# A change to a kernel

A Trainium2 kernel in raw Bass. Each change is traced through the code before it is run; then its result is given, and at the end why.

## The inputs

From the reference program:

~~~python
D_MODEL = 2048
BATCH = 1
SEQ = 256
DEPTH = 1
DEC_BATCH = 8
DEC_SEQ = 1
PAST_LEN = 2048
PAGE_SIZE = 128
S5_WIDTH = D_MODEL // 2
S5_GROUP = 16
S5_GROUPS = S5_WIDTH // S5_GROUP
S5_STATE = 64
HG_WIDTH = D_MODEL // 2
HG_HEAD_DIM = 128
HG_HEADS = HG_WIDTH // HG_HEAD_DIM
HG_CHUNK = 64
SPLIT_SIZES = (S5_WIDTH, HG_WIDTH, HG_WIDTH, HG_WIDTH, HG_WIDTH, D_MODEL, D_MODEL)
IN_COLS = sum(SPLIT_SIZES)
SPLIT_POINTS = tuple(np.cumsum(SPLIT_SIZES)[:-1].tolist())
N_GROUPS = 4
EXPERTS_PER_GROUP = 8
N_EXPERTS = N_GROUPS * EXPERTS_PER_GROUP
TOP_K = 2
D_EXPERT = 256
PLE_DIM = 256
DEEPNORM_ALPHA = (2 * DEPTH) ** 0.25
DEEPNORM_BETA = (8 * DEPTH) ** -0.25
LN_EPS = 1e-5
RMS_EPS = 1e-6
DT_MIN = 1e-3
DT_MAX = 1e-1
kernel_name = "s5_hgrn2_gated_parallel_hiermoe_decoder_step"
F32 = jnp.float32
~~~

The reference program's inputs, by name, type and shape:

~~~text
x_prompt: float32 [1, 256, 2048]
x_sample: float32 [8, 1, 2048]
p_prompt: float32 [1, 1, 256, 256]
p_sample: float32 [1, 8, 1, 256]
state_s5_re: float32 [1, 8, 64, 64]
state_s5_im: float32 [1, 8, 64, 64]
state_hgrn: float32 [1, 8, 8, 128, 128]
w_in: float32 [1, 2048, 9216]
s5_lambda_re: float32 [1, 64, 64]
s5_lambda_im: float32 [1, 64, 64]
s5_log_dt: float32 [1, 64]
s5_b_re: float32 [1, 64, 64, 16]
s5_b_im: float32 [1, 64, 64, 16]
s5_c_re: float32 [1, 64, 16, 64]
s5_c_im: float32 [1, 64, 16, 64]
s5_d: float32 [1, 1024]
s5_w_glu: float32 [1, 1024, 1024]
hg_lower_bounds: float32 [1, 1024]
hg_norm_gain: float32 [1, 128]
w_branch_a: float32 [1, 1024, 2048]
w_branch_b: float32 [1, 1024, 2048]
w_out: float32 [1, 2048, 2048]
ln1_gain: float32 [1, 2048]
ln1_bias: float32 [1, 2048]
w_group_router: float32 [1, 2048, 4]
b_group_router: float32 [1, 4]
w_expert_router: float32 [1, 2048, 32]
b_expert_router: float32 [1, 32]
w_exp_gate: float32 [1, 32, 2048, 256]
w_exp_up: float32 [1, 32, 2048, 256]
w_exp_down: float32 [1, 32, 256, 2048]
w_ple_proj: float32 [1, 256, 2048]
w_ple_gate: float32 [1, 2048, 2048]
ln2_gain: float32 [1, 2048]
ln2_bias: float32 [1, 2048]
~~~

## The kernel

This version passes the check below. Parts that the changes do not touch are left out, as marked.

~~~python
from contextlib import ExitStack
import numpy as np
import concourse.bass as bass
from concourse import mybir
F32 = mybir.dt.float32
F32R = mybir.dt.float32r
I32 = mybir.dt.int32
U32 = mybir.dt.uint32
ALU = mybir.AluOpType
ACT = mybir.ActivationFunctionType
AX_X = mybir.AxisListType.X
P = 128
D = 2048
KD = D // P
T = 256
NB = 8
NT = T + NB
HALF = 128
W = 1024
KW = W // P
NST = 32
# ... lines 22 to 70 left out
def build(nc, t, outs):
# ... lines 72 to 76 left out
    ZSZ = KW * NT * 4
# ... lines 78 to 80 left out
    R_AR = R_HI + RH * 8192
    assert R_AR + 59776 <= end
    used_const = [R_CONST]
    def at(name, off, shape, dt=F32):
        return nc.alloc_sbuf_tensor_at(name, shape, dt, offset=off)
    def const(name, shape, dt=F32):
        size = 4
        for s in shape[1:]:
            size *= s
        off = used_const[0]
        used_const[0] = off + (size + 31) // 32 * 32
        assert used_const[0] <= R_XT, name
        return at(name, off, shape, dt)
    ident = const("ident", [P, 128])
    lowtri = const("lowtri", [P, 128])
    iota = const("iota", [P, 128])
    ones = const("ones", [P, 128])
    small = const("small", [P, 16])
    maskJ, maskC, maskB, maskQ = small[:, 0:4], small[:, 4:6], small[:, 6:8], small[:, 8:16]
    router_at = used_const[0]
    used_const[0] += 2048
    masks_at = used_const[0]
    masks = const("masks", [P, 8, 128])
    dskip = const("dskip", [P, KW])
    gnorm = const("gnorm", [P, 1])
    lbraw = const("lbraw", [P, KW])
    lb = const("lb", [P, KW])
    oml = const("oml", [P, KW])
    sigtmp_at = used_const[0]
    sigtmp = const("sigtmp", [P, 2, NT])
    xs_at = used_const[0]
    xs = const("xs", [P, 2, 256])
    fin_at = used_const[0]
    fin = const("fin", [P, 2, NST])
    finT_at = used_const[0]
    finT = const("finT", [NST, 2, 128])
    ab = const("ab", [P, 2, NST])
    mag = const("mag", [P, NST])
    stats = const("stats", [P, 3, 4, 6])
    mv = const("mv", [P, 3, 2])
    rstd = const("rstd", [P, 3])
    nmr = const("nmr", [P, 3])
    XT = at("XT", R_XT, [P, KD, NT])
    U = at("U", R_Z, [P, KW, NT])
    Q = at("Q", R_Z + ZSZ, [P, KW, NT])
    FG = at("FG", R_Z + 2 * ZSZ, [P, KW, NT])
    IV = at("IV", R_Z + 3 * ZSZ, [P, KW, NT])
    G = at("G", R_Z + 4 * ZSZ, [P, KW, NT])
    GA = at("GA", R_GAB, [P, KD, NT])
    GB = at("GB", R_GAB + KD * NT * 4, [P, KD, NT])
    XH = at("XH", R_GAB, [P, KD, NT], F32R)
    XL = at("XL", R_GAB + KD * NT * 4, [P, KD, NT], F32R)
    raw = at("raw", R_RAW, [P, RD, 2048])
    lo = at("lo", R_RAW, [P, RD, 2048], F32R)
    hi = at("hi", R_HI, [P, RH, 2048], F32R)
    xtok = at("xtok", R_AR, [P, 3, D])
    Pr = at("Pr", R_AR, [P, NST, HALF])
# ... lines 138 to 147 stand in the diff
    o = R_Z + 4 * ZSZ
    yblk = at("yblk", o, [P, 2, NST, 32])
    o = R_Z + ZSZ
    ptmp = at("ptmp", o, [P, NST, 64])
    o = R_Z + 2 * ZSZ
    ptmp2 = at("ptmp2", o, [P, NST, 64])
    bbz = at("bbz", o, [P, 2, NST, 16])
    btmp = at("btmp", o + 4096, [P, NST, 16])
# ... lines 156 to 161 left out
    ublk = at("ublk", o + 5664, [P, KW, 4, NB])
    st1 = at("st1", o + 6688, [P, 256])
    st2 = at("st2", o + 7712, [P, 256])
    assert o + 8736 <= R_AR + 59392
    PP = at("PP", R_AR, [P, HG, T])
    SS = at("SS", R_AR + 4096, [P, HG, T])
    kt = at("kt", R_AR + 8192, [P, 2, HG, T])
    qt = at("qt", R_AR + 16384, [P, 2, HG, T])
# ... lines 170 to 183 left out
    YGH = at("YGH", R_AR, [P, KW, NT], F32R)
    YGL = at("YGL", R_AR + 51328, [P, KW, NT], F32R)
    YAH = at("YAH", R_AR + 2 * ZSZ, [P, KW, NT], F32R)
    YAL = at("YAL", R_AR + 3 * ZSZ, [P, KW, NT], F32R)
    YBH = at("YBH", R_AR + 4 * ZSZ, [P, KW, NT], F32R)
    YBL = at("YBL", R_AR + 5 * ZSZ, [P, KW, NT], F32R)
# ... lines 190 to 197 left out
    plebuf = at("plebuf", sigtmp_at, [P, 4, NT])
# ... lines 199 to 202 left out
    assert R_AR + 52384 + 8192 <= end
# ... lines 204 to 211 left out
    gsil = at("gsil", masks_at, [P, FE])
    hid = at("hid", masks_at + 1024, [P, FE])
    hidT = at("hidT", masks_at + 2048, [P, 2, 128])
    combg = at("combg", masks_at + 3072, [P, 2])
# ... lines 216 to 226 left out
    diag = at("diag", sigtmp_at, [P, 2, NT])
    spread_ln = at("spread_ln", R_AR + 16384, [P, 2, NT])
    small_at = [router_at]
    def router_small(name, shape, dt=F32):
# ... lines 231 to 235 left out
        assert small_at[0] <= router_at + 2048, name
# ... lines 237 to 262 left out
    ln1 = const("ln1", [P, 2, KD])
    lnk = const("lnk", [P, 2, KD])
    warm = const("warm", [P, 1])
    oh = const("oh", [P, 3, GROUPS])
    mem = const("mem", [P, 3, NEXP])
    comb = const("comb", [P, 3, NEXP])
    rank = const("rank", [P, 3, NEXP])
    flagf = const("flagf", [P, 2])
    flag = const("flag", [P, 1], I32)
    order = const("order", [P, NEXP], I32)
    with ExitStack() as ctx:
        def sem(name):
            return ctx.enter_context(nc.semaphore(name))
        bank = [ctx.enter_context(nc.psum_tensor(f"bank{n}", [P, 512], F32)) for n in range(8)]
# ... lines 277 to 286 left out
        acc_read = [sem(f"bank{m}_read") for m in range(4)]
# ... lines 288 to 299 left out
        bu_ready, bu_read = sem("bu_ready"), sem("bu_read")
        xt_ready, xt_used = sem("s5_x_ready"), sem("s5_x_used")
        fin_read = sem("s5_last_columns_read")
# ... lines 303 to 338 left out
            if n < N_BB:
                return view(t["s5_w_glu"], (n - N_GLU) % 2, (n - N_GLU) // 2, 4, 512)
            if n < N_BA:
                return view(t["w_branch_b"], (n - N_BB) % 2, (n - N_BB) // 2, 4, 512)
            if n < N_O:
                return view(t["w_branch_a"], (n - N_BA) % 2, (n - N_BA) // 2, 4, 512)
            return view(t["w_out"], (n - N_O) % 4, (n - N_O) // 4, 4, 512)
        def ahead_of(n):
# ... lines 347 to 353 stand in the diff
        fin_at = {}
        for i in range(NST // 2):
            fin_at.setdefault(min(int(s5_time(2 * i + 1) + 1.5), S5_END), []).append(i)
        s5_pe = {}
        for i in range(NST // 2):
            events = [(s5_time(2 * i) - 0.5, "in", i)]
            if i < NST // 2 - 1:
                events.append((s5_time(2 * i + 2) + 0.25, "out", i))
            for when, what, pair in events:
                s5_pe.setdefault(int(4 * when + 1e-6), []).append((when, what, pair))
# ... lines 364 to 439 left out
        def _(pe):
            ring = [4, 5, 6, 7]
            def side(name):
                b = ring[0]
                ring.append(ring.pop(0))
# ... lines 445 to 448 left out
                return bank[b]
            def stored(name):
                side_read(pe, name)
            def mm(out, w, x, start, stop):
                return nc.tensor.matmul(out, w, x, start=start, stop=stop)
# ... lines 454 to 466 left out
            def dense_chunk(n, blk, nk, kq, last_kq, xh, xl, xraw, slot, hslot, ahead=None):
                for m in range(4):
                    if ahead is not None:
# ... lines 470 to 472 left out
                    for k in range(nk):
                        cols = slice(k * 512 + m * 128, k * 512 + (m + 1) * 128)
                        first, stop = kq == 0 and k == 0, last_kq and k == nk - 1
                        kx = kq * nk + k
                        if xh is None:
                            ins = mm(bank[m][:, 0:NT], raw[:, slot, cols], xraw[:, kx], first, stop)
                        else:
                            ins = mm3(bank[m][:, 0:NT], hi[:, hslot, cols], lo[:, slot, cols],
                                      xh[:, kx], xl[:, kx], first, stop)
                    if last_kq and m < 3:
                        ins.then_inc(acc_ready, 1)
# ... lines 484 to 495 stand in the diff
            ybank = {}
            def s5_out(i):
                k, pair = divmod(i, 2)
                if pair == 0:
                    ybank[k] = side(("y", k))
                pe.wait_ge(xt_ready, 2 * i + 2)
                for ri in range(2):
                    for j in (2 * pair, 2 * pair + 1):
                        last = mm(ybank[k][32 * j:32 * j + 32, 0:T], CT[:, ri, k, 32 * j:32 * j + 32],
                                  xpair[i % 2][:, j % 2, ri, :], ri == 0, ri == 1)
                        if ri == 1:
                            last.then_inc(xt_used, 1)
                for ri in range(2):
                    for j in (2 * pair, 2 * pair + 1):
                        xv = xs[:, ri, :].rearrange("p (b t) -> p b t", b=NB)[:, :, 4 * k + j]
                        last = mm(ybank[k][32 * j:32 * j + 32, T:NT], CT[:, ri, k, 32 * j:32 * j + 32], xv,
                                  ri == 0, ri == 1)
                if pair == 1:
# ... lines 514 to 517 left out
            def hgrn(hg, p):
                H0 = hg * HG
                what, hh = p if isinstance(p, tuple) else (p, None)
                if p == 0:
                    if hg:
                        ring[:] = [6, 7]
# ... lines 524 to 532 left out
                    for name, src, h0 in (("sv", IV, H0), ("sk", kk, 0)):
                        b = side((name, hg))
                        for hh in range(HG):
                            last = nc.tensor.transpose(b[0:NB, hh * 128:(hh + 1) * 128],
                                                       src[:, h0 + hh, T:NT], ident[:, :])
                        last.then_inc(misc_ready, 1)
                if p in range(8):
                    if p:
                        pe.wait_ge(h_q, 7 * hg + p)
                    else:
                        pe.wait_ge(bu_read, NST)
                    for hp in range(2):
# ... lines 545 to 547 left out
                        for q in range(4):
                            hh, c = 2 * hp + q // 2, q % 2
                            cs = slice(c * 128, (c + 1) * 128)
                            kl = kk[:, hh, cs] if p <= 1 else kt[:, p % 2, hh, cs]
                            ql = Q[:, H0 + hh, cs] if p == 0 else qt[:, p % 2, hh, cs]
                            last = mm(bank[4 + n % 2][:, q * 128:(q + 1) * 128], kl, ql, True, True)
# ... lines 554 to 572 left out
                if what == "outer":
                    if hh == 0:
                        stored(("sk", hg))
                        pe.wait_ge(h_scread, 16 * hg + 16)
                        ring.extend([4, 5])
# ... lines 578 to 583 left out
                if what == "sample":
# ... lines 585 to 591 left out
                    for s in range(NB):
                        rows = slice(32 * (s % 4), 32 * (s % 4) + 32)
                        last = mm(b[rows, s // 4 * 128:(s // 4 + 1) * 128], Q[:, H0 + hh, T + s - 31:T + s + 1],
# ... lines 595 to 617 left out
            for c in range(N_GLU):
# ... lines 619 to 643 left out
                if c == 9:
# ... lines 645 to 648 left out
                        stored((5, ri, 1))
                    stored((5, 0, 0))
                    for ri in range(2):
                        for k in range(KW):
                            last = mm(b[:, ri * 256 + k * 32:ri * 256 + (k + 1) * 32], BBT[:, ri, k, :],
                                      ublk[:, k].rearrange("p j b -> p (j b)"), True, True)
                    last.then_inc(misc_ready, 1)
                    for ri in range(2):
# ... lines 657 to 664 stand in the diff
                    pe.wait_ge(bu_read, NST)
                    ring[:] = [6, 7]
                    pe.wait_ge(yt_ready, KW)
                    b = side("fin")
                    pe.wait_ge(fin_read, NST // 2)
                    for ri in range(2):
                        last = nc.tensor.transpose(b[0:NST, ri * 128:(ri + 1) * 128], fin[:, ri, :],
                                                   ident[:, :])
# ... lines 673 to 692 left out
            def dense(n0, n1, blk0, kqs, xh, xl, after=None, parts=(0, 0)):
                for n in range(n0, n1):
# ... lines 695 to 699 left out
                    if after is not None and kq == 1 and blk > blk0:
                        after(blk - blk0 - 1)
                if after is not None:
                    after((n1 - n0) // kqs - 1)
            ring[:] = [6, 7, 4, 5]
# ... lines 705 to 709 left out
            ring.remove(7)
# ... lines 711 to 722 left out
            def raw_logits(j):
# ... lines 724 to 728 left out
                for J in range(4 * j, 4 * j + 4):
                    last = mm(bank[7][0:36, 0:NT], wrr[:, J], XT[:, J], J == 0, J == KD - 1)
# ... lines 731 to 751 left out
            def keep_clock(n):
                for i in range(n):
                    mm(bank[0][:, 0:NT], MH[:, i % 4, 0:128], MH[:, i % 4, :], True, True)
            def fixed_counts():
                b = side("fixed")
                pe.wait_ge(oh_ready, 2)
                for tt, (t0, tn) in enumerate(TOK):
                    cs = slice(tt * FIXED, (tt + 1) * FIXED)
# ... lines 760 to 765 left out
            def counts():
                b = side("rank")
                pe.wait_ge(oh_ready, 3)
                for tt, (t0, tn) in enumerate(TOK):
                    cs = slice(tt * NEXP, (tt + 1) * NEXP)
# ... lines 771 to 785 left out
            def ple_gate(cb, kq):
# ... lines 787 to 790 left out
                for m in range(4):
                    if kq == 0:
                        banks_free(m)
                    for k in range(4):
                        last = mm(bank[m][:, 0:NT], mslot[c % RM][:, k * 512 + m * 128:k * 512 + (m + 1) * 128],
# ... lines 796 to 799 left out
            def ple_projection(cb):
                c = m_at["pp", cb]
                m_landed(pe, c)
                for m in range(4):
                    pe.wait_ge(ple_sig, 4 * cb + m + 1)
                    for k in range(2):
                        last = mm(bank[m][:, 0:NT], mslot[c % RM][:, k * 512 + m * 128:k * 512 + (m + 1) * 128],
# ... lines 807 to 832 left out
            def slots(rnd, g):
                ne = len(PLANS[rnd][g])
                blk, half, _ = block_of(rnd, g)
                cols, buf = slice(half * 128, (half + 1) * 128), blk % 2
# ... lines 837 to 878 left out
            def gate_up(rnd, g, between):
# ... lines 880 to 889 left out
                for s in range(4):
# ... lines 891 to 898 left out
                    for k in range(4):
                        kx = 4 * s + k
                        for i in range(ne):
                            rows = slice(width * i, width * (i + 1))
                            x = place_in_block * 128 + width * i
                            w = mslot[slot[i] % RM].rearrange("p (i k f) -> p k i f", k=4, i=2)
                            last = mm(bank[4][rows, :].rearrange("p (i f) -> p i f", i=2),
# ... lines 906 to 909 left out
            def down(rnd, g, after=None):
# ... lines 911 to 913 left out
                for h, (n0, n1) in enumerate(pieces(rnd, g)):
                    if after is not None and h:
# ... lines 916 to 920 left out
                    for nb in range(n0, n1):
                        banks_free(nb)
                        for j in range(2):
                            for i in range(ne):
                                rows = slice(width * i, width * (i + 1))
                                at_ = (j * (n1 - n0) + nb - n0) * 512
                                last = mm(bank[nb][rows, :], hidT[:, j, rows],
# ... lines 928 to 998 left out
        def _(sp):
            cc = t["consts"]
            def small_inputs():
                with nc.allow_non_contiguous_dma(reason="three short vectors, a feature on each partition"):
                    sp.dma_start(dskip[:, :], t["s5_d"][0].rearrange("(k p) -> p k", p=P)).then_inc(s_vec, 16)
                    sp.dma_start(lbraw[:, :], t["hg_lower_bounds"][0].rearrange("(k p) -> p k", p=P)).then_inc(
                        s_vec, 16)
                    sp.dma_start(gnorm[:, :], t["hg_norm_gain"][0].rearrange("(k p) -> p k", p=P)).then_inc(s_vec, 16)
# ... lines 1007 to 1110 left out
        def _(pool):
            def state_view(x, h):
                return x[0, :, h].rearrange("b k v -> k b v")
            for k in range(KD):
                side_read(pool, ("x", k))
                nc.gpsimd.tensor_tensor(XL[:, k, :], XT[:, k, :], XH[:, k, :].bitcast(F32),
                                        ALU.subtract).then_inc(xt_done, 1)
            pool.wait_ge(trig_done, 3)
            for n, w in enumerate(LEVELS[:-1]):
                cr = Pr[:, :, w - 1:w].to_broadcast([P, NST, w])
                ci = Pi[:, :, w - 1:w].to_broadcast([P, NST, w])
                for i, (dst, x, y, op) in enumerate(((Pr, cr, ci, ALU.subtract), (Pi, ci, cr, ALU.add))):
                    tmp = ptmp[:, :, 0:w]
                    new = dst[:, :, w:2 * w]
                    nc.gpsimd.tensor_tensor(tmp, Pr[:, :, 0:w], x, ALU.mult).then_inc(tab_part, 1)
                    nc.gpsimd.tensor_tensor(new, Pi[:, :, 0:w], y, ALU.mult).then_inc(tab_part, 1)
# ... lines 1127 to 1129 left out
            pool.wait_ge(xt_used, NST)
# ... lines 1131 to 1140 left out
            pool.wait_ge(xt_used, NST)
# ... lines 1142 to 1186 left out
        def _(act):
# ... lines 1188 to 1206 left out
            def hgrn(hg, p):
# ... lines 1208 to 1227 left out
                if what == "sample":
                    b, read = side(("o", hg, hh))
                    nc.scalar.activation(O4[:, hh, 0:T], b[:, 0:T], ACT.Copy)
                    nc.scalar.activation(sq[:, hh, 0:T], b[:, 0:T], ACT.Square).then_inc(read, 1)
                    b, read = side(("os", hg, hh))
                    nc.scalar.activation(osam[:, hh % 2, :], b[:, 0:256], ACT.Copy).then_inc(read, 1)
                if what == "turn":
# ... lines 1235 to 1237 left out
                    nc.scalar.activation(sq[:, hh, T:NT], of_sample, ACT.Square).then_inc(read, 1)
# ... lines 1239 to 1244 left out
            for c in range(N_GLU):
# ... lines 1246 to 1248 left out
                if c == 1:
# ... lines 1250 to 1253 left out
                    nc.scalar.activation(lbraw[:, :], lbraw[:, :], ACT.Exp).then_inc(lb_exp, 1)
                if c == 2:
                    act.wait_ge(ang_ready, 2)
                    nc.scalar.activation(Pi[:, :, 0], par[:, 4], ACT.Sin).then_inc(trig_done, 1)
                    nc.scalar.activation(Pr[:, :, 0], par[:, 5], ACT.Sin).then_inc(trig_done, 1)
# ... lines 1259 to 1269 left out
                for i in fin_at.get(c, []):
                    act.wait_ge(xt_ready, 2 * i + 2)
                    nc.scalar.activation(fin[:, :, 2 * i:2 * i + 2],
                                         xpair[i % 2][:, :, :, T - 1].rearrange("p t r -> p r t"),
                                         ACT.Copy).then_inc(fin_read, 1)
                if c == S5_END + 1:
                    act.wait_ge(yt_ready, KW)
# ... lines 1277 to 1301 left out
            for n in range(N_GLU, N_END):
# ... lines 1303 to 1310 left out
                if n < N_BB and n % 2 == 1:
                    blk, b0 = (n - N_GLU) // 2, BLK_GLU
                    for m in range(4):
# ... lines 1314 to 1316 left out
                        nc.scalar.activation(sigtmp[:, k % 2, :], bank[m][:, 0:NT], ACT.Sigmoid).then_inc(
# ... lines 1318 to 1334 left out
                if n == N_END - 1:
                    to_htok(3)
                    act.wait_ge(logT_done, 1)
                    nc.scalar.activation(logT[:, :], bank[7][0:36, 0:NT], ACT.Copy).then_inc(logT_read, 1)
# ... lines 1339 to 1350 left out
            for half in range(2):
                ks = slice(8 * half, 8 * half + 8)
# ... lines 1353 to 1366 left out
            def ple_sigmoid(cb):
                if cb:
                    act.wait_ge(misc_ready, misc["ple", cb - 1, 2][0] + 1)
                for m in range(4):
# ... lines 1371 to 1374 left out
                    nc.scalar.activation(plebuf[:, m, :], bank[m][:, 0:NT], ACT.Sigmoid).then_inc(ple_sig, 1)
            def slots(rnd, g):
# ... lines 1377 to 1381 left out
                for i in range(ne):
                    rows = slice(width * i, width * (i + 1))
                    last = nc.scalar.activation(combg[rows, g % 2:g % 2 + 1], b[rows, i:i + 1], ACT.Copy)
                last.then_inc(read, 1)
            def gather(rnd, blk, u):
                b, read = side(("ga", rnd, blk, u))
                n = 128 * len(BLOCKS[rnd][blk])
                for k in range(2 * u, 2 * u + 2):
                    cs = slice(k % 2 * 256, k % 2 * 256 + n)
# ... lines 1391 to 1393 left out
            def store(rnd, g):
                for nb in range(4):
# ... lines 1396 to 1402 left out
                    nc.scalar.activation(outh[:, nb % 2, :], bank[nb][:, :], ACT.Copy).then_inc(out_high, 1)
            def silu(rnd, g):
                gate_up_done(act, rnd, g)
                nc.scalar.activation(gsil[:, :], bank[4][:, 0:FE], ACT.Silu).then_inc(silu_done, 1)
# ... lines 1407 to 1410 left out
            def expert_round(rnd):
# ... lines 1412 to 1416 left out
                for g in range(groups):
                    nxt = next_block(rnd, g)
                    early = 6 if nxt is not None else 0
# ... lines 1420 to 1434 left out
                    for u in range(early, 8 if nxt is not None else early):
# ... lines 1436 to 1462 left out
        def _(dve):
# ... lines 1464 to 1466 left out
            def link(ins):
                count[0] += 1
                ins.then_inc(chain, 1)
            def settle():
                dve.wait_ge(chain, count[0])
            def side(name):
                n, b, use = misc[name]
                dve.wait_ge(misc_ready, n + 1)
                return bank[b], misc_read[b]
            def low(n):
                s = split_count(n)
                dve.wait_ge(hi_done, s + 1)
                v.tensor_tensor(lo[:, n % RD, :], raw[:, n % RD, :], hi[:, s % RH, :].bitcast(F32),
                                ALU.subtract).then_inc(lo_done, 1)
# ... lines 1481 to 1487 left out
            def lower_bounds():
                dve.wait_ge(lb_exp, 1)
                link(v.reciprocal(oml[:, :], lbraw[:, :]))
                settle()
                link(v.tensor_tensor(oml[:, :], oml[:, :], lbraw[:, :], ALU.mult))
                settle()
                link(v.tensor_tensor(lb[:, :], oml[:, :], oml[:, :], ALU.subtract))
                settle()
                link(v.tensor_scalar(oml[:, :], lb[:, :], -1.0, 1.0, ALU.mult, ALU.add))
                settle()
            def params_1():
# ... lines 1499 to 1508 left out
                link(v.tensor_scalar(par[:, 6], par[:, 6], magic, None, ALU.subtract))
# ... lines 1510 to 1516 left out
            def params_2():
# ... lines 1518 to 1521 left out
                link(v.tensor_copy(mag[:, :], par[:, 3]))
                link(v.tensor_tensor(ab[:, 0], par[:, 3], Pr[:, :, 0], ALU.mult))
                link(v.tensor_tensor(ab[:, 1], par[:, 3], Pi[:, :, 0], ALU.mult))
# ... lines 1525 to 1538 left out
                link(v.tensor_tensor(par[:, 12], par[:, 12], par[:, 13], ALU.subtract))
# ... lines 1540 to 1543 left out
            def input_matrix():
                zr = par[:, 10].unsqueeze(2).to_broadcast([P, NST, 16])
                zi = par[:, 12].unsqueeze(2).to_broadcast([P, NST, 16])
                dve.wait_ge(s_bc, 16 * 6)
                for ri, (x, y, op) in enumerate(((0, 1, ALU.subtract), (1, 0, ALU.add))):
# ... lines 1549 to 1566 left out
            def last_powers(i, steps):
# ... lines 1568 to 1570 left out
                cr = Pr[:, :, w - 1:w].to_broadcast([P, NST, w])
                ci = Pi[:, :, w - 1:w].to_broadcast([P, NST, w])
                dst, x, y, op = ((Pr, cr, ci, ALU.subtract), (Pi, ci, cr, ALU.add))[i]
                new = dst[:, :, w:2 * w]
                if 0 in steps:
                    link(v.tensor_tensor(ptmp2[:, :, :], Pr[:, :, 0:w], x, ALU.mult))
                if 1 in steps:
                    link(v.tensor_tensor(new, Pi[:, :, 0:w], y, ALU.mult))
# ... lines 1579 to 1582 left out
            def spread_u():
                for m in range(4):
                    dve.wait_ge(acc_read[m], 2)
                for j in range(4):
                    last = v.tensor_tensor(ublk[:, :, j, :], U[:, :, T:NT],
                                           maskJ[:, j:j + 1].unsqueeze(2).to_broadcast([P, KW, NB]), ALU.mult)
                last.then_inc(ublk_ready, 1)
            def sample_states():
# ... lines 1591 to 1594 left out
                ar = ab[:, 0].unsqueeze(1).to_broadcast([P, NB, NST])
                ai = ab[:, 1].unsqueeze(1).to_broadcast([P, NB, NST])
                for ri, (x, y, op) in enumerate(((ar, ai, ALU.subtract), (ai, ar, ALU.add))):
                    link(v.tensor_tensor(bt(st1[:, :]), bt(sT[:, 0]), x, ALU.mult))
                    link(v.tensor_tensor(bt(st2[:, :]), bt(sT[:, 1]), y, ALU.mult))
                    settle()
                    link(v.tensor_tensor(st1[:, :], st1[:, :], st2[:, :], op))
                    settle()
                    link(v.tensor_tensor(xs[:, ri].rearrange("p (b t) -> p t b", b=NB),
                                         st1[:, :].rearrange("p (b t) -> p t b", b=NB),
                                         b[:, ri * 256:(ri + 1) * 256].rearrange("p (t b) -> p t b", b=NB),
                                         ALU.add))
# ... lines 1607 to 1648 stand in the diff
                b, read = side(("y", k))
                v.scalar_tensor_tensor(out=U[:, k, :], in0=U[:, k, :], scalar=dskip[:, k:k + 1],
                                       in1=b[:, 0:NT], op0=ALU.mult, op1=ALU.add).then_inc(read, 1)
                if k == KW - 1:
                    side_read(dve, ("y", k - 1))
                    side_read(dve, ("y", k))
                    settle()
                    v.memset(told, 0.0).then_inc(yt_ready, KW)
            def level(hg, i):
# ... lines 1658 to 1660 left out
                qv = Q[:, H0:H0 + HG, 0:T]
                kv = kk[:, :, 0:T]
# ... lines 1663 to 1671 left out
                else:
                    for h in range(HG):
                        link(v.tensor_tensor(
                            qt[:, i % 2, h].rearrange("p (b u w) -> p b u w", u=2, w=w)[:, :, 1, :],
                            Q[:, H0 + h, 0:T].rearrange("p (b u w) -> p b u w", u=2, w=w)[:, :, 1, :],
# ... lines 1677 to 1679 left out
                    else:
                        for h in range(HG):
                            last = v.tensor_tensor(
                                kt[:, i % 2, h].rearrange("p (b u w) -> p b u w", u=2, w=w)[:, :, 0, :],
                                kk[:, h, 0:T].rearrange("p (b u w) -> p b u w", u=2, w=w)[:, :, 0, :],
# ... lines 1685 to 1691 left out
                nb_ = HG * T // (2 * w)
# ... lines 1693 to 1698 left out
            def scores(hg, i):
                for hp in range(2):
# ... lines 1701 to 1706 left out
                    v.copy_predicated(
                        Sc[:, 2 * hp:2 * hp + 2].rearrange("p h c t -> p (h c) t"),
                        masks[:, i, :].bitcast(U32).unsqueeze(1).to_broadcast([P, 4, 128]),
                        bank[4 + n % 2][:, :].rearrange("p (q t) -> p q t", q=4)).then_inc(h_scread, 1)
            def spread(hg, hh):
# ... lines 1712 to 1715 left out
                v.tensor_tensor(svblk[:, :, :],
                                svq[:, hh * 128:(hh + 1) * 128].bitcast(F32).unsqueeze(1).to_broadcast([P, NB, 128]),
                                maskQ.unsqueeze(2).to_broadcast([P, NB, 128]),
                                ALU.mult).then_inc(h_blk, 1)
            def sample_lows(hg):
                for n, (name, dst, quads) in enumerate((("sv", svq, (32, 96)), ("sk", skq, (64, 96)))):
                    b, read = side((name, hg))
                    dve.wait_ge(h_kvh, 4 * hg + 2 * n + 2)
                    for r0 in quads:
                        last = v.tensor_tensor(dst[r0:r0 + NB, :], b[0:NB, :], dst[0:NB, :].bitcast(F32),
                                               ALU.subtract)
# ... lines 1727 to 1730 left out
            def hgrn(hg, p):
                H0 = hg * HG
                what, hh = p if isinstance(p, tuple) else (p, None)
                if p == 0:
                    for m in range(4):
                        dve.wait_ge(acc_read[m], 6)
                    if hg == 0:
                        lower_bounds()
                        dve.wait_ge(xt_used, NST)
                    for h in range(H0, H0 + HG):
                        link(v.tensor_scalar(FG[:, h, :], FG[:, h, :], oml[:, h:h + 1], lb[:, h:h + 1],
# ... lines 1742 to 1749 left out
                    link(v.tensor_copy(PP[:, :, :], FG[:, H0:H0 + HG, 0:T]))
# ... lines 1751 to 1755 left out
                if p in range(1, 8):
                    if p < 7:
                        level(hg, p + 1)
                    else:
                        dve.wait_ge(h_sc, 16 * hg + 14)
                        v.tensor_tensor(kt[:, 0], kk[:, :, 0:T], SS[:, :, :], ALU.mult).then_inc(h_kts, 1)
                        link(v.tensor_tensor(qt[:, 0], Q[:, H0:H0 + HG, 0:T], PP[:, :, :], ALU.mult))
# ... lines 1763 to 1766 left out
                if p == 9:
# ... lines 1768 to 1770 left out
                    for h in range(HG):
                        last = v.scalar_tensor_tensor(out=Sf[:, h, :], in0=S0[:, h, :],
                                                      scalar=PP[:, h, T - 1:T], in1=b[:, h * 128:(h + 1) * 128],
# ... lines 1774 to 1779 left out
                if what == "outer":
                    h = H0 + hh
                    dve.wait_ge(h_stq[h % 2], 16 * (h // 2 + 1))
                    for half in range(2):
                        b, read = side(("ou", hg, hh, half))
                        for s in range(4):
                            bs = half * 4 + s
                            last = v.scalar_tensor_tensor(out=stS[:, h % 2, bs, :], in0=stS[:, h % 2, bs, :],
                                                          scalar=FG[:, h, T + bs:T + bs + 1],
# ... lines 1789 to 1805 left out
                if p == "norm":
                    for m in range(4):
                        dve.wait_ge(acc_read[m], 10)
                    for hh in range(HG):
                        b, read = side(("rb", hg, hh))
                        h = H0 + hh
                        v.scalar_tensor_tensor(out=O4[:, hh, :], in0=O4[:, hh, :], scalar=gnorm[:, 0:1],
# ... lines 1813 to 1818 left out
            for c in range(N_GLU):
                if c + 1 < 4 * SPLIT_IN:
                    low(c + 1)
                if c == 0:
                    dve.wait_ge(dt_exp, 1)
                    v.tensor_copy(parnat[:, 2, :].rearrange("t (g n) -> t g n", g=2),
                                  dtn[:, :].unsqueeze(2).to_broadcast([NST, 2, 64])).then_inc(dt_wide, 1)
                if c == 1:
                    params_1()
                    dve.wait_ge(s_vec, 48)
                    v.tensor_tensor(lbraw[:, :], lbraw[:, :], lbraw[:, :], ALU.subtract).then_inc(lb_diff, 1)
# ... lines 1830 to 1845 left out
                for tau in s5_at.get(c, []):
                    s5(tau)
                    if tau % 4 == 1 and tau > 4:
                        s5_y(tau // 4 - 1)
                if c == S5_END:
                    s5_y(KW - 1)
# ... lines 1852 to 1859 left out
                for hg, p in hg_at.get(c, []):
                    hgrn(hg, p)
                    if (hg, p) == (1, ("turn", 3)):
                        for i in range(2):
                            js = slice(4 * i, 4 * i + 4)
                            dve.wait_ge(a_hi, 1 + i)
                            v.tensor_tensor(YGL[:, js, :], U[:, js, :], YGH[:, js, :].bitcast(F32),
                                            ALU.subtract).then_inc(a_lo, 1)
# ... lines 1868 to 1870 left out
            v.tensor_tensor(YBL[:, :, :], G[:, :, :], YBH[:, :, :].bitcast(F32), ALU.subtract).then_inc(a_lo, 1)
            def groups_of_tokens():
# ... lines 1873 to 1894 left out
                v.tensor_tensor(gex[:, :, :], logit[:, :, 0:4], gmx[:, :, 0:1].to_broadcast([P, 3, 4]),
                                ALU.subtract).then_inc(gm_neg, 1)
# ... lines 1897 to 1899 left out
                last = v.tensor_tensor(oh[:, :, :], iota[:, 0:4].unsqueeze(1).to_broadcast([P, 3, 4]),
# ... lines 1901 to 1903 left out
            def experts_of_tokens():
                link(v.tensor_tensor(inall[:, :, :].rearrange("p t (g e) -> p t g e", g=GROUPS),
                                     logit[:, :, 4:36].rearrange("p t (g e) -> p t g e", g=GROUPS),
                                     oh[:, :, :].unsqueeze(3).to_broadcast([P, 3, GROUPS, EPG]), ALU.mult))
# ... lines 1908 to 1916 left out
                v.tensor_tensor(rsm[:, :, 0], emx[:, :, 1], emx[:, :, 0], ALU.subtract).then_inc(e_diff, 1)
# ... lines 1918 to 2050 left out
            for n in range(N_GLU, N_END):
                for ahead in ahead_of(n):
                    low(ahead)
                if N_GLU < n <= N_BB and n % 2 == 0:
# ... lines 2055 to 2057 left out
                    v.tensor_tensor(YAL[:, js, :], U[:, js, :], YAH[:, js, :].bitcast(F32),
                                    ALU.subtract).then_inc(a_lo, 1)
                if N_BA < n <= N_O and n % 2 == 0:
# ... lines 2061 to 2063 left out
                    v.tensor_tensor(ML[:, js, :], GA[:, js, :], MH[:, js, :].bitcast(F32),
                                    ALU.subtract).then_inc(a_lo, 1)
# ... lines 2066 to 2075 left out
                if N_BB <= n < N_BA and n % 2 == 1:
                    for m in range(4):
                        J = 4 * ((n - N_BB) // 2) + m
                        summed(dve, BLK_BB + J // 4, m)
                        v.tensor_tensor(GB[:, J, :], bank[m][:, 0:NT], GB[:, J, :], ALU.mult).then_inc(
                            acc_read[m], 1)
                if N_BA <= n < N_O and n % 2 == 1:
                    blk = (n - N_BA) // 2
                    for m in range(4):
                        J = 4 * blk + m
                        summed(dve, BLK_BA + blk, m)
                        v.tensor_tensor(GA[:, J, :], bank[m][:, 0:NT], GA[:, J, :], ALU.mult).then_inc(
# ... lines 2088 to 2094 left out
                if N_O <= n and (n - N_O) % 4 == 3:
                    for m in range(4):
                        J = n - N_O - 3 + m
                        summed(dve, BLK_O + J // 4, m)
                        v.scalar_tensor_tensor(out=XT[:, J, :], in0=XT[:, J, :], scalar=ALPHA,
                                               in1=bank[m][:, 0:NT], op0=ALU.mult, op1=ALU.add).then_inc(
# ... lines 2101 to 2141 left out
            def sample_low():
                dve.wait_ge(h_high, 1)
                v.tensor_tensor(hS[32:32 + NB], by_k(htok[0:NB, 2, :]), hS[0:NB].bitcast(F32),
                                ALU.subtract).then_inc(split_done, 1)
            def prompt_lows():
                for half in range(2):
                    ks = slice(8 * half, 8 * half + 8)
                    for tt in range(2):
                        dve.wait_ge(h_high, 2 + 2 * half + tt)
                        v.tensor_tensor(hL[:, tt, ks], by_k(htok[:, tt, :])[:, ks], hH[:, tt, ks].bitcast(F32),
                                        ALU.subtract).then_inc(split_done, 1)
# ... lines 2153 to 2179 left out
            def ple_product(cb):
                for m in range(4):
# ... lines 2182 to 2185 left out
                    v.tensor_tensor(plebuf[:, m, :], bank[m][:, 0:NT], plebuf[:, m, :], ALU.mult).then_inc(
# ... lines 2187 to 2215 left out
            def store(rnd, g, nb):
                dve.wait_ge(out_high, 4 * (first_group[rnd] + g) + nb + 1)
                v.tensor_tensor(outl[:, nb % 2, :], bank[nb][:, :], outh[:, nb % 2, :].bitcast(F32),
                                ALU.subtract).then_inc(out_low, 1)
# ... lines 2220 to 2238 left out
            def expert_round(rnd):
# ... lines 2240 to 2250 left out
                for g in range(groups):
                    if (rnd, g) == (0, 1):
                        dve.wait_ge(zeroed, 6)
                    if (rnd, g) == (0, groups - 1):
                        dve.wait_ge(row_high, 1)
                        v.tensor_tensor(rowlo[:, :], ln2row[:, :], rowhi[:, :].bitcast(F32),
                                        ALU.subtract).then_inc(row_low, 1)
# ... lines 2258 to 2301 left out
            def final_norm(again):
# ... lines 2303 to 2316 left out
                for tt, (t0, tn) in enumerate(TOK):
                    for step in range(2):
                        for half in range(2):
                            cs = slice(1024 * half, 1024 * (half + 1))
                            if step == 0:
                                v.scalar_tensor_tensor(out=ynorm[0:tn, tt, cs], in0=atok[0:tn, tt, cs],
                                                       scalar=mv[0:tn, tt, 0:1], in1=ln2[0:tn, 0, cs],
                                                       op0=ALU.subtract, op1=ALU.mult).then_inc(gained, 1)
# ... lines 2325 to 2359 left out
~~~

## The check

Each version is built for the chip and then run in the instruction-level simulator with its race detector on. The run must end, and the outputs must be finite and agree with the reference within bounds. A version can fail by a data race, a semaphore race, a deadlock, NaN or inf, wrong values, a read of memory that it has not written, or a refusal by the build. The simulator fills memory that was never written with NaN and refuses most reads of bytes that still belong to an earlier tile. The race detector takes semaphore waits and drains, with what follows from them, as order. Queue order serves between TensorE's matmuls and transposes, except in the row-tile case below; on another engine it does not order a compute instruction's write after an earlier compute instruction's read, whatever the distance. It also counts as data races, when nothing orders them, two engines on one PSUM bank and 32-partition quadrant, reads included; two matmuls from different row tiles of one tiling mode into one bank and quadrant; and two Pool instructions in which different Q7 cores both read or both write the same 16 partitions, the cores being counted from each operand's start partition. A wait on an engine's compute instruction covers its earlier compute instructions. Most reads of SBUF or PSUM bytes last written under another tensor's name are refused, padding included.

## Change 1, to the kernel above

~~~diff
--- before.py
+++ after.py
@@ -138,10 +138,10 @@
     Pi = at("Pi", R_AR + 16384, [P, NST, HALF])
     BBT = at("BBT", R_AR + 32768, [P, 2, KW, 128])
     CT = at("CT", R_AR + 40960, [P, 2, KW, 128])
-    wA = at("wA", R_AR + 49152, [P, 2, T])
-    wB = at("wB", R_AR + 51200, [P, 2, T])
-    ws = at("ws", R_AR + 53248, [P, 2, T])
-    xpair = [at("xpair0", R_AR + 55296, [P, 2, 2, T]), at("xpair1", masks_at, [P, 2, 2, T])]
+    wA = at("wA", R_AR + 49152, [P, 2, 2, T])
+    wB = at("wB", R_AR + 53248, [P, 2, 2, T])
+    assert router_at + 8192 <= sigtmp_at + 2 * NT * 4
+    xpair = [at("xpair0", router_at, [P, 2, 2, T]), at("xpair1", router_at + 4096, [P, 2, 2, T])]
     o = R_Z + 3 * ZSZ
     braw = at("braw", o, [P, 2, NST, 16])
     craw = at("craw", o + 4096, [P, 2, KW, 64])
@@ -347,7 +347,7 @@
             return (n + 1,) if n + 1 < N_END else ()
         s5_at = {}
         def s5_time(tau):
-            return 13 + 1.5 * tau if tau < 21 else 43.75 + 0.75 * (tau - 20)
+            return 13 + 1.3 * tau if tau < 24 else 43.75 + 0.75 * (tau - 23)
         for tau in range(NST):
             s5_at.setdefault(int(s5_time(tau) + 1e-6), []).append(tau)
         S5_END = int(s5_time(NST - 1)) + 1
@@ -484,12 +484,12 @@
                 ins.then_inc(chunk_used, 1)
             def s5_in(i):
                 if i >= 1:
-                    pe.wait_ge(bu_read, 2 * i - 1)
+                    pe.wait_ge(bu_read, 2 * i)
                 for ri in range(2):
                     for tau in (2 * i, 2 * i + 1):
                         k, j = divmod(tau, 4)
                         rows = slice(32 * j, 32 * j + 32)
-                        last = mm(bank[4 + tau % 3][:, ri * T:(ri + 1) * T], BBT[rows, ri, k, :],
+                        last = mm(bank[4 + tau % 2][:, ri * T:(ri + 1) * T], BBT[rows, ri, k, :],
                                   U[rows, k, 0:T], True, True)
                         if ri == 1:
                             last.then_inc(bu_ready, 1)
@@ -657,8 +657,8 @@
                         stored((6, ri, 0))
                         stored((6, ri, 1))
                 if c == 10:
-                    ring[:] = [7]
-                    for b in (4, 5, 6):
+                    ring[:] = [6, 7]
+                    for b in (4, 5):
                         pe.wait_ge(misc_read[b], uses[b])
                 if c == S5_END:
                     s5_out(NST // 2 - 1)
@@ -1607,42 +1607,55 @@
                     settle()
                 v.memset(told, 0.0).then_inc(read, 1)
             def s5(tau):
-                dve.wait_ge(bu_ready, tau + 1)
-                bu = bank[4 + tau % 3][:, :].rearrange("p (r t) -> p r t", r=4)
-                x = xpair[tau // 2 % 2][:, tau % 2]
+                i, second = divmod(tau, 2)
+                pair = slice(2 * i, 2 * i + 2)
+                x = xpair[i % 2]
+                def four(z):
+                    return z.rearrange("p r (h t) -> p (r h) t", h=2)
                 def tab(tb):
-                    return tb[:, tau, :].unsqueeze(1).to_broadcast([P, 2, HALF])
-                def four(x):
-                    return x.rearrange("p r (h t) -> p (r h) t", h=2)
-                link(v.tensor_tensor(four(wA[:, :, :]), bu, Pr[:, tau, :].unsqueeze(1).to_broadcast([P, 4, HALF]),
-                                     ALU.mult))
-                if tau:
-                    dve.wait_ge(xt_ready, tau)
-                v.tensor_tensor(four(wB[:, :, :]), bu, Pi[:, tau, :].unsqueeze(1).to_broadcast([P, 4, HALF]),
-                                ALU.mult).then_inc(bu_read, 1)
-                dve.wait_ge(bu_read, tau + 1)
-                link(v.tensor_tensor(wA[:, 0], wA[:, 0], wB[:, 1], ALU.add))
-                link(v.tensor_tensor(wA[:, 1], wA[:, 1], wB[:, 0], ALU.subtract))
-                settle()
-                if tau >= 4:
-                    dve.wait_ge(xt_used, tau - 3)
-                    dve.wait_ge(fin_read, tau // 2 - 1)
-                m = mag[:, tau:tau + 1].to_broadcast([P, HALF])
-                for h in range(2):
+                    return tb[:, pair, :].unsqueeze(2).to_broadcast([P, 2, 2, HALF])
+                def scans(h):
                     hs = slice(h * HALF, (h + 1) * HALF)
-                    for ri in range(2):
-                        init = 0.0 if h == 0 else x[:, ri, HALF - 1:HALF]
-                        link(v.tensor_tensor_scan(ws[:, ri, hs], m, wA[:, ri, hs], init, ALU.mult, ALU.add))
+                    for q in range(2):
+                        m = mag[:, 2 * i + q:2 * i + q + 1].to_broadcast([P, HALF])
+                        for ri in range(2):
+                            init = 0.0 if h == 0 else x[:, q, ri, HALF - 1:HALF]
+                            link(v.tensor_tensor_scan(wA[:, q, ri, hs], m, wA[:, q, ri, hs], init,
+                                                      ALU.mult, ALU.add))
                     settle()
-                    link(v.tensor_tensor(x[:, :, hs], ws[:, :, hs], tab(Pr), ALU.mult))
-                    link(v.tensor_tensor(wB[:, :, hs], ws[:, :, hs], tab(Pi), ALU.mult))
+                def turn_back(h):
+                    hs = slice(h * HALF, (h + 1) * HALF)
+                    link(v.tensor_tensor(x[:, :, :, hs], wA[:, :, :, hs], tab(Pr), ALU.mult))
+                    link(v.tensor_tensor(wB[:, :, :, hs], wA[:, :, :, hs], tab(Pi), ALU.mult))
                     settle()
-                    link(v.tensor_tensor(x[:, 0, hs], x[:, 0, hs], wB[:, 1, hs], ALU.subtract))
-                    last = v.tensor_tensor(x[:, 1, hs], x[:, 1, hs], wB[:, 0, hs], ALU.add)
-                    if h == 0:
-                        link(last)
-                        settle()
-                last.then_inc(xt_ready, 1)
+                    link(v.tensor_tensor(x[:, :, 0, hs], x[:, :, 0, hs], wB[:, :, 1, hs], ALU.subtract))
+                    return v.tensor_tensor(x[:, :, 1, hs], x[:, :, 1, hs], wB[:, :, 0, hs], ALU.add)
+                if not second:
+                    for q in range(2):
+                        dve.wait_ge(bu_ready, 2 * i + q + 1)
+                        bu = bank[4 + q][:, :].rearrange("p (r t) -> p r t", r=4)
+                        if i and q == 0:
+                            dve.wait_ge(xt_ready, 2 * i)
+                        for z, tb in ((wA, Pr), (wB, Pi)):
+                            last = v.tensor_tensor(four(z[:, q]), bu,
+                                                   tb[:, 2 * i + q, :].unsqueeze(1).to_broadcast([P, 4, HALF]),
+                                                   ALU.mult)
+                            if z is wA:
+                                link(last)
+                        last.then_inc(bu_read, 1)
+                    dve.wait_ge(bu_read, 2 * i + 2)
+                    link(v.tensor_tensor(wA[:, :, 0], wA[:, :, 0], wB[:, :, 1], ALU.add))
+                    link(v.tensor_tensor(wA[:, :, 1], wA[:, :, 1], wB[:, :, 0], ALU.subtract))
+                    settle()
+                    scans(0)
+                    return
+                if i >= 2:
+                    dve.wait_ge(xt_used, 2 * i - 2)
+                    dve.wait_ge(fin_read, i - 1)
+                link(turn_back(0))
+                settle()
+                scans(1)
+                turn_back(1).then_inc(xt_ready, 2)
             def s5_y(k):
                 if k == 0:
                     dve.wait_ge(s_vec, 48)
~~~

### Trace

1. The diff, hunk by hunk.
 - Addresses: `wA` and `wB` become `[P, 2, 2, T]` at R_AR+49152 and R_AR+53248, and `ws` goes. `xpair0` leaves R_AR+55296 for `router_at`, `xpair1` leaves `masks_at` for `router_at + 4096`, and an assert is added.
 - `s5_time`: the slope becomes 1.3 up to tau 23, then 0.75.
 - `s5_in`: waits `bu_read` 2i and uses banks 4 and 5.
 - c == 10: the ring is `[6, 7]`, and waits cover banks 4 and 5.
 - `s5`: works on a pair; the even tau multiplies and scans the first half, the odd tau finishes. Semaphores: chain, bu_ready, bu_read, xt_ready, xt_used, fin_read.

2. Sizes of the arena buffers. `[P, 2, 2, T]` is 2*2*256*4 = 4096 bytes. `wA` covers R_AR+49152..53248 and `wB` covers 53248..57344. The old `xpair0` ended at 59392, so these bytes stay inside the former extent, below the asserted R_AR+59776. `CT` is 2*8*128*4 = 8192 bytes and ends at 49152. These do not collide with one another.

3. Constants area, in bytes from `router_at`. `used_const[0] += 2048` puts `masks_at` at 2048. `masks` is 8*128*4 = 4096 and ends at 6144. The next consts are printed without a gap: `dskip` [P, 8] takes 6144..6176, `gnorm` 6176..6208 (4 bytes rounded to 32), `lbraw` 6208..6240, `lb` 6240..6272, `oml` 6272..6304. `sigtmp` is 2*264*4 = 2112 bytes, so 6304..8416. The new assert compares 8192 with 8416 and holds, so the build goes on. `xpair0` is 0..4096: the router area and the first half of `masks`. `xpair1` is 4096..8192: the second half of `masks`, then `dskip`, `gnorm`, `lbraw`, `lb`, `oml` and most of `sigtmp`. Before, `xpair1` was 2048..6144, exactly `masks`. Question: are any of the five vectors live while S5 runs?

4. Who writes `dskip`, and when? `sp.dma_start(dskip[:, :], ...)`, with the loads of `lbraw` and `gnorm`, gives `s_vec` 16 each. At c == 1 DVE executes `dve.wait_ge(s_vec, 48)`, so all three have landed by chunk 1. The first `s5` stands at c = int(13) = 13. The load therefore precedes every write of `xpair`, ordered by that wait.

5. Who writes those bytes next? Offset 6144 is 2048 into `xpair1`, and one q holds 2*256*4 = 2048 bytes, so `dskip` is `xpair1[:, 1, 0, 0:8]`. Pair i = 1 (tau 2 and 3) uses `xpair[1]`. At tau = 3, `turn_back(0)` runs `v.tensor_tensor(x[:, :, :, hs], wA[:, :, :, hs], tab(Pr), ALU.mult)` with hs = 0:128, covering q = 1, ri = 0, columns 0..127. All eight columns of `dskip`, then `gnorm`, `lbraw`, `lb` and `oml` (columns 8..39 of the same row), receive state values under the name xpair1.

6. Who reads `dskip` after that? `if tau % 4 == 1 and tau > 4: s5_y(tau // 4 - 1)` gives `s5_y(0)` after `s5(5)`. It executes `scalar=dskip[:, k:k + 1]`. Pair 2 (tau 4, 5) writes `xpair0`, so the last writer of those bytes is `xpair1` at tau 3. No printed line reloads `dskip`: `if k == 0: dve.wait_ge(s_vec, 48)` asks for a count already reached at chunk 1. The check refuses most reads of bytes last written under another tensor's name. This is a fault on every schedule, since writer and reader are both DVE instructions in program order.

7. A second victim: `lower_bounds` reads `lbraw` in `v.reciprocal(oml[:, :], lbraw[:, :])`. Its Exp is done by ACT at c == 1, while `hgrn(0, 0)` calls it after `dve.wait_ge(xt_used, NST)`, hence after S5. `xpair1` lies over it by then. The same refusal would come later. `gnorm` at the "norm" step is a third.

8. Can something fail sooner? Build legality of the new operands: `tab` is `[P, 2, 2, HALF]`, a partition dim and three free dims with a step of 0, and the others have no more. `four(z[:, q])` is `[P, 4, 128]`. The scan writes over its own input at the same start, element for element. All inputs start at partition 0, and only one tensor input is in PSUM. The Trainium skill's VectorE limit of one PSUM tensor input is kept.

9. Semaphores on the first trips. i = 0: PE fills banks 4 and 5 and `bu_ready` goes to 2. DVE multiplies q = 0, then q = 1, and `bu_read` reaches 2. PE's pair 1 waits `bu_read` 2: satisfied, and both banks were read. Tau 1 ends with `.then_inc(xt_ready, 2)`, so `s5_out(0)`, waiting 2, passes. i = 1 waits `xt_ready` 2 before overwriting `wA`. i = 2 at tau 5 waits `xt_used` 2 and `fin_read` 1, which are pair 0's two increments and its one. For i = 15: `xt_used` 28 and `fin_read` 14. Counts agree, totals are 32 for `bu_read` and `xt_ready`.

10. Order inside a pair: the VectorE page says a same-engine read after a write needs a semaphore. The q products are followed by `dve.wait_ge(bu_read, 2 * i + 2)`, the adds by `settle()`, and `scans(0)` ends with a settle. `turn_back` settles between products and sums, and `link(turn_back(0)); settle()` precedes the seed `x[:, q, ri, HALF - 1:HALF]`. The two scan halves are separated likewise.

11. Schedule. Tau 23 is at 42.9, tau 24 at 44.5, tau 31 at 49.75, so S5_END = 50. `s5_out(i)` comes after the odd tau of its pair, and pair i+1's input needs only the even tau of pair i. No cycle appears. Bank 6 now stays in the side ring at c == 10; the `side` wait inside it is left out, and so are the loads of `masks` and the router area.

12. Weighing. The certain fault is the overlap of `xpair1` with the live vectors, first met when `s5_y(0)` reads `dskip`. Were the read allowed, U would be wrong in value, but the refusal comes first. The left-out loads into the router area and `masks` could race, which is only possible. The forecast is a refused read of another tensor's bytes.

Verdict before the run: it reads memory that it has not written, or goes out of bounds (chance of passing: 4 in 100).

### Result

The version read memory that it had not written, or went out of bounds.

~~~text
RuntimeError: Attempt to read data for sbuf tensor dskip_55 (id: 12) accessed memory that's potentially conflicting with
  - xpair1_91 (line 85, 
~~~

## Trying a fix

Steps 5 and 6 found this: the message refuses `dskip_55` (id 12) for bytes of `xpair1_91`, whose own "line 85" is where the text is cut. Allocating all five live vectors, `lbraw` and `gnorm` included, below `router_at` leaves one 8256-byte run, so `xpair` needs no other home.

~~~diff
--- before.py
+++ after.py
@@ -98,8 +98,4 @@
     small = const("small", [P, 16])
     maskJ, maskC, maskB, maskQ = small[:, 0:4], small[:, 4:6], small[:, 6:8], small[:, 8:16]
-    router_at = used_const[0]
-    used_const[0] += 2048
-    masks_at = used_const[0]
-    masks = const("masks", [P, 8, 128])
     dskip = const("dskip", [P, KW])
     gnorm = const("gnorm", [P, 1])
@@ -107,4 +103,8 @@
     lb = const("lb", [P, KW])
     oml = const("oml", [P, KW])
+    router_at = used_const[0]
+    used_const[0] += 2048
+    masks_at = used_const[0]
+    masks = const("masks", [P, 8, 128])
     sigtmp_at = used_const[0]
     sigtmp = const("sigtmp", [P, 2, NT])
~~~

The run from `router_at` is now 2048 + 4096 + 2112 = 8256 bytes, so both pairs end 64 bytes inside `sigtmp` and no vector lies under them. The constants' total and `sigtmp_at` stay; `router_at` and `masks_at` rise by 160. What remains is a left-out early use of `sigtmp` or the router area, or a left-out buffer at `masks_at` that runs past `masks`. Both look less likely than a pass. Chance of passing: 82 in 100.

The patched version passed the check.

The run confirms that the overlap is cured and that the check finds no fault behind it; the patched version was not run on a chip. The patch keeps every line of change 1. In "all five live vectors", three are live: the printed lines first write `oml` and `lb` in `lower_bounds`, after S5. In "both pairs end 64 bytes inside `sigtmp`", `xpair0` ends within `masks`, and `xpair1` ends 64 bytes before the end of `sigtmp`.

## Why change 1 failed

The rule comes from the check's text: most reads of SBUF or PSUM bytes last written under another tensor's name are refused. Before the change, `xpair1` sat at `masks_at` and ended exactly where `dskip` began. A chip would be harmed too: writer and reader are both DVE instructions, the write first in program order and no reload between them in the printed code, so by the code `dskip` would hold state values and U would come out wrong (not run).

The trace in hindsight. Steps 3, 5 and 6 decided it: the byte sum, the place of `dskip` in `xpair1`, and the read in `s5_y(0)`. Step 7 is false in "calls it after `dve.wait_ge(xt_used, NST)`": in `hgrn`, `lower_bounds()` stands before that wait. Its place after S5 still holds: no `s5` call stands between it and that wait, and by the printed code `xt_used` reaches NST only after DVE has run every `s5`. The overlap of `lbraw` and `gnorm` that step 7 names is real by the addresses, and the patched version lacks it, since both moved with `dskip`. The possible race of loads in step 12 rests on left-out lines. In the patched version the two `xpair` buffers still cover the router area and `masks`, and its pass settles that doubt for the simulator.

To carry over. When a buffer at a fixed address is moved across a run of packed constants, list every constant inside its byte range and when it is written and read. One that is read after the buffer's writes must be written again in between, and none may be written while the buffer's values are still needed. An assert on the end of the range shows neither.
